# A change to a kernel

A Trainium2 kernel in Tile for eight cores. Each change is traced through the code before it is run; then its result is given, and at the end why.

## The inputs

From the reference program:

~~~python
D_MODEL = 1024
BATCH = 1
SEQ = 256
DEPTH = 2
N_EVEN = (DEPTH + 1) // 2
N_ODD = DEPTH // 2
HEAD_DIM = 64
N_HEADS = D_MODEL // HEAD_DIM
N_KV_HEADS = 4
GROUP = N_HEADS // N_KV_HEADS
Q_WIDTH = N_HEADS * HEAD_DIM
KV_WIDTH = N_KV_HEADS * HEAD_DIM
QKV_WIDTH = Q_WIDTH + 2 * KV_WIDTH
WINDOW = 128
BLOCK = 128
NEG_INF = -1e30
POOL_WINDOWS = (2, 4, 8, 16)
N_POOL_GROUPS = len(POOL_WINDOWS)
POOL_GROUP_DIM = D_MODEL // N_POOL_GROUPS
D_FF = 2816
N_EXPERTS = 8
TOP_K = 2
D_FF_EXPERT = 3584
RMS_EPS = 1e-5
kernel_name = "hybrid_swa_sink_alibi_pool_moe_trunk"
_drawn_inputs = setup_float32
def setup_float32(seed: int = 0) -> dict:
    key = jax.random.key(0)
    ks = jax.random.split(key, 24)
    f32 = jnp.float32
    nrm = lambda k, shape, scale: jax.random.normal(k, shape, f32) * scale
    gain = lambda k, shape: 1.0 + 0.05 * jax.random.normal(k, shape, f32)
    return {
        "x": jax.random.normal(ks[0], (BATCH, SEQ, D_MODEL), f32),
        "attn_norm": gain(ks[1], (N_EVEN, D_MODEL)),
        "attn_w_qkv": nrm(ks[2], (N_EVEN, D_MODEL, QKV_WIDTH), D_MODEL ** -0.5),
        "attn_sinks": nrm(ks[3], (N_EVEN, N_HEADS), 0.5),
        "attn_w_o": nrm(ks[4], (N_EVEN, Q_WIDTH, D_MODEL), Q_WIDTH ** -0.5),
        "ffn_norm": gain(ks[5], (N_EVEN, D_MODEL)),
        "ffn_w_gate": nrm(ks[6], (N_EVEN, D_MODEL, D_FF), D_MODEL ** -0.5),
        "ffn_w_up": nrm(ks[7], (N_EVEN, D_MODEL, D_FF), D_MODEL ** -0.5),
        "ffn_w_down": nrm(ks[8], (N_EVEN, D_FF, D_MODEL), D_FF ** -0.5),
        "pool_norm": gain(ks[9], (N_ODD, D_MODEL)),
        "pool_w": nrm(ks[10], (N_ODD, N_POOL_GROUPS, POOL_GROUP_DIM, POOL_GROUP_DIM), POOL_GROUP_DIM ** -0.5),
        "pool_scale": gain(ks[11], (N_ODD, D_MODEL)),
        "moe_norm": gain(ks[12], (N_ODD, D_MODEL)),
        "moe_w_router": nrm(ks[13], (N_ODD, D_MODEL, N_EXPERTS), D_MODEL ** -0.5),
        "moe_w_gate": nrm(ks[14], (N_ODD, N_EXPERTS, D_MODEL, D_FF_EXPERT), D_MODEL ** -0.5),
        "moe_w_up": nrm(ks[15], (N_ODD, N_EXPERTS, D_MODEL, D_FF_EXPERT), D_MODEL ** -0.5),
        "moe_w_down": nrm(ks[16], (N_ODD, N_EXPERTS, D_FF_EXPERT, D_MODEL), D_FF_EXPERT ** -0.5),
        "final_norm": gain(ks[17], (D_MODEL,)),
    }
def setup_float32(seed=0):
    import zlib
    import numpy as np
    out = dict(_drawn_inputs(seed))
    spreads = {}
    factors = {}
    for name, (base, spread) in spreads.items():
        noise = np.random.default_rng([zlib.crc32(name.encode()), seed]).standard_normal(out[name].shape)
        drawn = base * np.exp(spread * noise) if base else spread * noise
        out[name] = __import__('jax').numpy.asarray(drawn.astype(out[name].dtype))
    for name, factor in factors.items():
        out[name] = (out[name] * factor).astype(out[name].dtype)
    return out
def setup_inputs():
    return {k: jnp.asarray(v).astype(jnp.bfloat16) for k, v in setup_float32(0).items()}
~~~

## The kernel

This version passes the check below.

~~~python
import numpy as np
import ml_dtypes
from concourse import mybir
import concourse.bass as bass
A3 = ("core_a", "core_b", "hbm")
G8 = [list(range(8))]
BF = mybir.dt.bfloat16
F32 = mybir.dt.float32
I32 = mybir.dt.int32
AF = mybir.ActivationFunctionType
OP = mybir.AluOpType
AX = mybir.AxisListType
EPS = 1e-5
REG = ((0, 128), (130, 256))
SCW = 387
def input_shard_spec():
    return {
        "attn_sinks": (None, A3),
        "attn_w_o": (None, None, A3),
        "ffn_w_gate": (None, None, A3),
        "ffn_w_up": (None, None, A3),
        "ffn_w_down": (None, A3, None),
        "moe_w_gate": (None, A3, None, None),
        "moe_w_up": (None, A3, None, None),
        "moe_w_down": (None, A3, None, None),
    }
def _tables():
    q = np.arange(128)[:, None]
    dist = np.zeros((128, SCW), np.float32)
    for b, (c0, n) in enumerate(REG):
        d = b * 128 + q - np.arange(n)[None, :]
        dist[:, c0 : c0 + n] = np.where((d >= 0) & (d < 128), d, 1e33)
    slopes = np.exp2(-8.0 * np.arange(1, 17) / 16).astype(np.float32)
    core = np.zeros((8, 128, 4), np.float32)
    hi = slopes.astype(ml_dtypes.bfloat16).astype(np.float32)
    mix = np.zeros((8, 48, 4, 32), np.float32)
    for r in range(8):
        for hh in range(2):
            core[r, :, 2 * hh] = -hi[2 * r + hh]
            core[r, :, 2 * hh + 1] = hi[2 * r + hh] - slopes[2 * r + hh]
        for g, w in enumerate((2, 4, 8, 16)):
            for t in range(32):
                tok = 32 * r + t
                for j in range(min(w, tok + 1)):
                    mix[r, 16 + t - j, g, t] += 1.0 / min(tok + 1, w)
                mix[r, 16 + t, g, t] -= 1.0
    bf = np.zeros((128, 4, 128), np.float32)
    bf[:, 0, :] = np.eye(128)
    bf[:, 1, :] = np.triu(np.ones((128, 128)), 1)
    bf[:, 2:4, :] = np.arange(256).reshape(1, 2, 128)
    b16 = ml_dtypes.bfloat16
    return dist.astype(b16), core, bf.astype(b16), mix.reshape(8, 48, 128).astype(b16)
def kernel(tc, ins, outs):
    nc = tc.nc
    t_dist, t_core, t_bf, t_mix = _tables()
    d_dist = nc.inline_tensor(t_dist, name="t_dist")
    d_core = nc.inline_tensor(t_core, name="t_core")
    d_bf = nc.inline_tensor(t_bf, name="t_bf")
    d_mix = nc.inline_tensor(t_mix, name="t_mix")
    dve, act, pool, pe, sp_q = nc.vector, nc.scalar, nc.gpsimd, nc.tensor, nc.sync
    seq = []
    pin = tc.keep_in_program_order
    def exchange(dst, src, **kw):
        seq.append(0)
        with tc.collective(replica_groups=G8, shared_outs=[dst], sems=1, stream=f"e{len(seq)}") as cc:
            (r,) = cc.sems
            inc = cc.remote_dma_broadcast_einops(dst, src, remote_sem=r, **kw)
            cc.wait_inc(r, inc, acquire=[dst])
    def rsqrt(out, ms, pinned=True):
        n = out.shape[0]
        ln = act.activation(out=out, in_=ms, func=AF.Ln, bias=eps[0:n, :])
        if pinned:
            pin(ln)
        act.activation(out=out, in_=out, func=AF.Exp, scale=-0.5)
    with tc.sbuf_pool(name="keep", bufs=1) as kp, tc.psum_pool(name="ps", bufs=1) as pp:
        wg = kp.tile([128, 8, 3584], BF, name="wg")
        wu = kp.tile([128, 8, 3584], BF, name="wu")
        cbf = kp.tile([128, 4, 128], BF, name="cbf")
        gain = kp.tile([128, 40], F32, name="gain")
        onesm = kp.tile([128, 128], BF, name="onesm")
        ones1 = kp.tile([128, 128], BF, name="ones1")
        x3T = kp.tile([128, 8, 32], F32, name="x3T")
        eps = kp.tile([128, 1], F32, name="eps")
        ident = cbf[:, 0, :]
        G_FFN, G_POOL, G_MOE, G_FIN, G_SCALE = 0, 8, 16, 24, 32
        def ps(tag, shape, dt, name):
            return pp.tile(shape, dt, tag=tag, name=name)
        def warm(n, rhs):
            for _ in range(n):
                pin(pe.matmul(uqs[1][:, 1, :], lhsT=ones1[:], rhs=rhs, start=True, stop=True))
        def lnexp():
            pin(act.preload_act_table_set("natural_log_exp_and_others"))
        def silu():
            pin(act.preload_act_table_set("silu_and_others"))
        uqs = [ps("ch"[i], [128, 2, 256], F32, f"uq{i}") for i in range(2)]
        with tc.sbuf_pool(name="front", bufs=1) as fp:
            x_sb = fp.tile([128, 2, 1024], BF, name="x_sb", tag="T1")
            xv = ins["x"][0, :, :].rearrange("(t p) f -> p t f", p=128)
            for t in range(2):
                sp_q.dma_start(out=x_sb[:, t, :], in_=xv[:, t, :])
            act.dma_start(out=cbf[:, 0, :], in_=d_bf[:, 0, :])
            graw_a = fp.tile([8, 128], BF, name="graw_a")
            act.dma_start(out=graw_a[:], in_=ins["attn_norm"][0, :].rearrange("(k p) -> k p", p=128))
            wo = fp.tile([128, 8, 128], BF, name="wo")
            sp_q.dma_start(out=wo[:], in_=ins["attn_w_o"][0, :, :].rearrange("(p k) c -> p k c", p=128))
            pid = sp_q.partition_id()
            core = fp.tile([128, 4], F32, name="core")
            sp_q.dma_start(out=core[:], in_=d_core[bass.ds(pid, 1), :, :].rearrange("o p c -> (o p) c"))
            wqkv = fp.tile([128, 8, 320], BF, name="wqkv", tag="W6")
            wv_ = ins["attn_w_qkv"][0, :, :].rearrange("(k p) c -> p k c", p=128)
            sp_q.dma_start(out=wqkv[:, :, 0:128], in_=wv_[:, :, bass.ds(pid * 128, 128)])
            kcol = (pid // 2) * 64
            sp_q.dma_start(out=wqkv[:, :, 128:192], in_=wv_[:, :, bass.ds(kcol + 1024, 64)])
            sp_q.dma_start(out=wqkv[:, :, 256:320], in_=wv_[:, :, bass.ds(kcol + 1280, 64)])
            dist = fp.tile([128, SCW], BF, name="dist")
            pool.dma_start(out=dist[:], in_=d_dist[:, :])
            sink = fp.tile([128, 2], BF, name="sink")
            pool.dma_start(out=sink[:], in_=ins["attn_sinks"][0, :].partition_broadcast(128))
            g_raw = fp.tile([40, 128], BF, name="g_raw")
            for i, n in enumerate(["ffn_norm", "pool_norm", "moe_norm", "final_norm", "pool_scale"]):
                src = ins[n][:] if n == "final_norm" else ins[n][0, :]
                pool.dma_start(out=g_raw[8 * i : 8 * i + 8, :], in_=src.rearrange("(k p) -> k p", p=128))
            pid_pe = pe.partition_id()
            fg = fp.tile([128, 8, 352], BF, name="fg")
            fu = fp.tile([128, 8, 352], BF, name="fu")
            fd = fp.tile([128, 3, 1024], BF, name="fd")
            fuv = ins["ffn_w_up"][0, :, :].rearrange("(k p) c -> p k c", p=128)
            fgv = ins["ffn_w_gate"][0, :, :].rearrange("(k p) c -> p k c", p=128)
            for w, v_ in ((fu, fuv), (fg, fgv)):
                for k in range(0, 8, 4):
                    sp_q.dma_start(out=w[:, k : k + 4, :], in_=v_[:, k : k + 4, :])
            for c in range(2):
                sp_q.dma_start(out=fd[:, c, :], in_=ins["ffn_w_down"][0, c * 128 : (c + 1) * 128, :])
            sp_q.dma_start(out=fd[0:96, 2, :], in_=ins["ffn_w_down"][0, 256:352, :])
            mix = fp.tile([48, 4, 32], BF, name="mix")
            sp_q.dma_start(out=mix[:], in_=d_mix[bass.ds(pid, 1), :, :].rearrange("o p (g t) -> (o p) g t", g=4))
            wp = fp.tile([128, 4, 2, 256], BF, name="wp")
            pwv = ins["pool_w"][0, :, :, :].rearrange("g (c p) d -> p g c d", p=128)
            for g in range(0, 4, 2):
                sp_q.dma_start(out=wp[:, g : g + 2, :, :], in_=pwv[:, g : g + 2, :, :])
            wr = fp.tile([128, 8, 8], BF, name="wr")
            pool.dma_start(out=wr[:], in_=ins["moe_w_router"][0, :, :].rearrange("(k p) e -> p k e", p=128))
            pool.dma_start(out=cbf[:, 1:4, :], in_=d_bf[:, 1:4, :])
            mg = ins["moe_w_gate"][0, 0, :, :].rearrange("(k p) c -> p k c", p=128)
            mu = ins["moe_w_up"][0, 0, :, :].rearrange("(k p) c -> p k c", p=128)
            for j in range(7):
                for w, m_ in ((wg, mg), (wu, mu)):
                    for k in range(8):
                        sp_q.dma_start(out=w[:, k, j * 512 : (j + 1) * 512], in_=m_[:, k, j * 512 : (j + 1) * 512])
            wz = fp.tile([128, 256], BF, name="wz")
            dve.memset(ones1[:], 1.0)
            dve.memset(wz[:], 0.5)
            dve.memset(uqs[1][:], 0.0)
            warm(16, wz[:])
            dve.memset(eps[:], EPS)
            lnexp()
            dve.memset(onesm[:], 1.0 / 1024)
            dve.memset(uqs[0][:], 0.0)
            x1p_ = fp.tile([128, 8, 272], BF, name="x1p_")
            pool.memset(x1p_[:, :, 0:16], 0.0)
            snd = fp.tile([128, 2, 8, 4, 48], BF, name="snd")
            pool.memset(snd[:, :, 0, :, 0:16], 0.0)
            gpa = ps("g", [128, 8], BF, "gpa")
            pe.transpose(gpa[:], graw_a[:], cbf[0:8, 0, 0:8])
            gain_a = fp.tile([128, 8], F32, name="gain_a")
            dve.tensor_copy(out=gain_a[:], in_=gpa[:])
            diag = fp.tile([128, 4, 128], BF, name="diag")
            for i in range(4):
                dve.tensor_scalar(out=diag[:, i, :], in0=ident, scalar1=core[:, i : i + 1], scalar2=None, op0=OP.mult)
            ssq = fp.tile([128, 2], F32, name="ssq")
            rs = fp.tile([128, 2], F32, name="rs")
            junk = [fp.tile([128, 1024], BF, name=f"junk{t}") for t in range(2)]
            xn = fp.tile([128, 2, 1024], BF, name="xn", tag="T2")
            xnT = fp.tile([128, 8, 256], BF, name="xnT", tag="T3")
            act.activation(out=junk[0][:], in_=x_sb[:, 0, :], func=AF.Square, scale=1.0 / 32, accum_out=ssq[:, 0:1])
            dve.scalar_tensor_tensor(out=junk[1][:], in0=x_sb[:, 1, :], scalar=1.0 / 1024, in1=x_sb[:, 1, :], op0=OP.mult, op1=OP.mult, accum_out=ssq[:, 1:2])
            for t in range(2):
                rsqrt(rs[:, t : t + 1], ssq[:, t : t + 1], pinned=False)
                dve.tensor_scalar(out=xn[:, t, :], in0=x_sb[:, t, :], scalar1=rs[:, t : t + 1], scalar2=None, op0=OP.mult)
                xpa = ps("ab"[t], [128, 5, 128], BF, f"xpa{t}")
                xpb = ps("de"[t], [128, 3, 128], BF, f"xpb{t}")
                for k in range(8):
                    pe.transpose(xpa[:, k, :] if k < 5 else xpb[:, k - 5, :], xn[:, t, k * 128 : (k + 1) * 128], ident)
                warm(2 + t, wz[:])
                dve.tensor_tensor(out=xnT[:, 0:5, t * 128 : (t + 1) * 128], in0=xpa[:], in1=gain_a[:, 0:5].unsqueeze(2).to_broadcast([128, 5, 128]), op=OP.mult)
                for k in range(5, 8):
                    act.activation(out=xnT[:, k, t * 128 : (t + 1) * 128], in_=xpb[:, k - 5, :], func=AF.Copy, scale=gain_a[:, k : k + 1])
            dve.tensor_copy(out=wqkv[:, :, 192:256], in_=wqkv[:, :, 128:192])
            qp = ps("f", [128, 256], F32, "qp")
            kpp = ps("g", [128, 256], F32, "kpp")
            vp = ps("d", [128, 2, 64], F32, "vp")
            sps = [ps("ab"[hh], [128, SCW], F32, f"sp{hh}") for hh in range(2)]
            for hh in range(2):
                for i in range(2):
                    pe.matmul(sps[hh][:], lhsT=diag[:, 2 * hh + i, :], rhs=dist[:], start=(i == 0), stop=False)
                for c0, n in REG:
                    pe.matmul(sps[hh][:, c0 + n : c0 + n + 1], lhsT=ident, rhs=sink[:, hh : hh + 1], start=False, stop=False)
            for k in range(8):
                pe.matmul(qp[:], lhsT=wqkv[:, k, 0:128], rhs=xnT[:, k, :], start=(k == 0), stop=(k == 7))
            for k in range(8):
                pe.matmul(kpp[:], lhsT=wqkv[:, k, 128:256], rhs=xnT[:, k, :], start=(k == 0), stop=(k == 7))
            qT = fp.tile([128, 256], BF, name="qT")
            kT = fp.tile([128, 256], BF, name="kT")
            v = fp.tile([128, 2, 64], BF, name="v")
            act.activation(out=qT[:], in_=qp[:], func=AF.Copy, scale=0.125)
            dve.tensor_copy(out=kT[:], in_=kpp[:])
            for t in range(2):
                for k in range(8):
                    pe.matmul(vp[:, t, :], lhsT=xnT[:, k, t * 128 : (t + 1) * 128], rhs=wqkv[:, k, 256:320], start=(k == 0), stop=(k == 7))
            act.copy(out=v[:], in_=vp[:])
            m = fp.tile([128, 2, 2], F32, name="m")
            den = fp.tile([128, 2, 2], F32, name="den")
            oT = fp.tile([128, 256], BF, name="oT")
            for hh in range(2):
                lo = 64 * hh
                sp = sps[hh]
                p = fp.tile([128, SCW], BF, name=f"p{hh}")
                pb = fp.tile([128, 384], BF, name=f"pb{hh}")
                for b, (c0, n) in enumerate(REG):
                    pe.matmul(sp[:, c0 : c0 + n], lhsT=qT[lo : lo + 64, b * 128 : (b + 1) * 128], rhs=kT[lo : lo + 64, 0:n], start=False, stop=(b == 1))
                for b, (c0, n) in enumerate(REG):
                    dve.tensor_reduce(out=m[:, hh, b : b + 1], in_=sp[:, c0 : c0 + n + 1], axis=AX.X, op=OP.max, negate=True)
                    act.activation(out=p[:, c0 : c0 + n + 1], in_=sp[:, c0 : c0 + n + 1], func=AF.Exp, bias=m[:, hh, b : b + 1], accum_out=den[:, hh, b : b + 1])
                dve.reciprocal(out=den[:, hh, :], in_=den[:, hh, :])
                for b, (c0, n) in enumerate(REG):
                    dve.tensor_scalar(out=pb[:, 128 * b : 128 * b + n], in0=p[:, c0 : c0 + n], scalar1=den[:, hh, b : b + 1], scalar2=None, op0=OP.mult)
                ptp = ps("ed"[hh], [128, 3, 128], BF, f"ptp{hh}")
                for i in range(3):
                    pe.transpose(ptp[:, i, :], pb[:, i * 128 : (i + 1) * 128], ident)
                pT = fp.tile([128, 3, 128], BF, name=f"pT{hh}")
                dve.tensor_copy(out=pT[:], in_=ptp[:])
                op_ = ps("fg"[hh], [128, 256], F32, f"op{hh}")
                pe.matmul(op_[lo : lo + 64, 0:128], lhsT=v[:, 0, :], rhs=pT[:, 0, :], start=True, stop=True)
                pe.matmul(op_[lo : lo + 64, 128:256], lhsT=v[:, 0, :], rhs=pT[:, 1, :], start=True, stop=False)
                pe.matmul(op_[lo : lo + 64, 128:256], lhsT=v[:, 1, :], rhs=pT[:, 2, :], start=False, stop=True)
                act.copy(out=oT[lo : lo + 64, :], in_=op_[lo : lo + 64, :])
            oA = fp.tile([128, 8, 256], BF, name="oA", tag="T1b")
            exchange(oA[:], oT[:], repeat="R (a b) f -> S (R a) b f", sizes={"b": 8})
            xop = ps("d", [128, 2, 128], BF, "xop")
            for t in range(2):
                pe.transpose(xop[:, t, :], x_sb[:, t, bass.ds(pid_pe * 128, 128)], ident)
            xoT = fp.tile([128, 256], F32, name="xoT")
            act.copy(out=xoT[:], in_=xop[:].rearrange("p t c -> p (t c)"))
            gp = ps("e", [128, 40], BF, "gp")
            pe.transpose(gp[:], g_raw[:], cbf[0:40, 0, 0:40])
            dve.tensor_copy(out=gain[:], in_=gp[:])
            for w in (fu, fg):
                for k in range(8):
                    dve.tensor_scalar(out=w[:, k, :], in0=w[:, k, :], scalar1=gain[:, G_FFN + k : G_FFN + k + 1], scalar2=None, op0=OP.mult)
            warm(18, oT[:])
            x1p = ps("f", [128, 256], F32, "x1p")
            for r in range(8):
                pe.matmul(x1p[:], lhsT=wo[:, r, :], rhs=oA[:, r, :], start=(r == 0), stop=(r == 7))
            x1s = fp.tile([128, 256], BF, name="x1s")
            dve.tensor_tensor(out=x1s[:], in0=x1p[:], in1=xoT[:], op=OP.add)
            x1A = x1p_[:, :, 16:272]
            exchange(x1A, x1s[:], repeat="R p f -> S p R f")
            for g in range(4):
                for c in range(2):
                    pin(dve.tensor_scalar(out=wp[:, g, c, :], in0=wp[:, g, c, :], scalar1=gain[:, G_POOL + 2 * g + c : G_POOL + 2 * g + c + 1], scalar2=None, op0=OP.mult))
            wrf = fp.tile([128, 8, 8], F32, name="wrf")
            dve.tensor_tensor(out=wrf[:], in0=wr[:], in1=gain[:, G_MOE : G_MOE + 8].unsqueeze(2).to_broadcast([128, 8, 8]), op=OP.mult)
            warm(12, x1s[:])
            sq = fp.tile([128, 8, 256], BF, name="sq", tag="T3")
            act.activation(out=sq[:, 4:8, :], in_=x1A[:, 4:8, :], func=AF.Square)
            dve.tensor_tensor(out=sq[:, 0:4, :], in0=x1A[:, 0:4, :], in1=x1A[:, 0:4, :], op=OP.mult)
            MS = (128, 128, 96)
            gps = [ps(t_, [128, 256], F32, f"gp{i}")[:] for i, t_ in enumerate("bda")]
            ups = [uqs[0][:, 0, :], uqs[1][:, 0, :], ps("e", [128, 256], F32, "up2")[:]]
            msp = ps("g", [128, 256], F32, "msp")[:]
            rsb = fp.tile([128, 256], F32, name="rsb")
            aT = fp.tile([128, 3, 256], BF, name="aT")
            for c in range(3):
                M = MS[c]
                for w, o in ((fu, ups[c]), (fg, gps[c])):
                    for k in range(8):
                        pe.matmul(o[:M, :], lhsT=w[:, k, c * 128 : c * 128 + M], rhs=x1A[:, k, :], start=(k == 0), stop=(k == 7))
                    if c == 0 and w is fu:
                        for k in range(8):
                            pe.matmul(msp, lhsT=onesm[:], rhs=sq[:, k, :], start=(k == 0), stop=(k == 7))
                        rsqrt(rsb[:], msp)
                gs = fp.tile([128, 256], F32, name=f"gs{c}", tag=f"gs{c%2}")
                us = fp.tile([128, 256], F32, name=f"us{c}", tag=f"us{c%2}")
                dve.tensor_tensor(out=us[:M], in0=ups[c][:M], in1=rsb[:M], op=OP.mult)
                dve.tensor_tensor(out=gs[:M], in0=gps[c][:M], in1=rsb[:M], op=OP.mult)
                act.activation(out=gs[:M], in_=gs[:M], func=AF.Silu)
                dve.tensor_tensor(out=aT[:M, c, :], in0=gs[:M], in1=us[:M], op=OP.mult)
            rcv = fp.tile([128, 2, 8, 192], BF, name="rcv", tag="W6")
            dpt = {t_: ps(t_, [128, 256], F32, f"dp{t_}")[:] for t_ in "fgbdea"}
            dps = [dpt["f"], dpt["g"], uqs[0][:, 0, :], dpt["b"], uqs[1][:, 0, :], dpt["d"], dpt["e"], dpt["a"]]
            for k in range(8):
                dp = dps[k]
                for c in range(3):
                    pe.matmul(dp, lhsT=fd[: MS[c], c, k * 128 : (k + 1) * 128], rhs=aT[: MS[c], c, :], start=(c == 0), stop=(c == 2))
                h, kh = k // 4, k % 4
                src = dp.rearrange("p (s t) -> p s t", s=8)
                (dve.tensor_copy if k % 2 == 0 else act.copy)(out=snd[:, h, :, kh, 16:48], in_=src)
                if k % 2 == 1:
                    dve.tensor_copy(out=snd[:, h, 1:8, kh - 1 : kh + 1, 0:16], in_=snd[:, h, 0:7, kh - 1 : kh + 1, 32:48])
                if kh == 3:
                    exchange(rcv[:, h, :, :], snd[:, h, :, :, :].rearrange("p s k t -> p s (k t)"), rearrange="R p S f -> S p R f")
            lnexp()
            x2b = fp.tile([128, 8, 48], BF, name="x2b")
            sq2 = fp.tile([128, 8, 48], BF, name="sq2")
            x2o = fp.tile([128, 8, 32], F32, name="x2o")
            zb = fp.tile([48, 4, 256], BF, name="zb")
            mixs = fp.tile([48, 4, 32], BF, name="mixs")
            warm(14, aT[:, 1, :])
            ms2 = uqs[0][0:48, 1, 0:1]
            for h in range(2):
                x2p = ps("bd"[h], [128, 4, 48], F32, f"x2p{h}")
                if h == 1:
                    warm(3, aT[:, 1, :])
                pin(pe.matmul(x2p[:], lhsT=ident, rhs=x1p_[:, 4 * h : 4 * h + 4, bass.ds(pid_pe * 32, 48)], start=True, stop=False))
                for r in range(8):
                    pin(pe.matmul(x2p[:].rearrange("p k t -> p (k t)"), lhsT=ident, rhs=rcv[:, h, r, :], start=False, stop=(r == 7)))
                dve.tensor_copy(out=x2b[:, 4 * h : 4 * h + 4, :], in_=x2p[:])
                act.activation(out=sq2[:, 4 * h : 4 * h + 4, :], in_=x2b[:, 4 * h : 4 * h + 4, :], func=AF.Square)
                dve.tensor_copy(out=x2o[:, 4 * h : 4 * h + 4, :], in_=x2p[:, :, 16:48])
                for gg in range(2):
                    g = 2 * h + gg
                    z = ps("efga"[g], [48, 256], F32, f"z{g}")
                    for c in range(2):
                        pe.matmul(z[:], lhsT=x2b[:, 2 * g + c, :], rhs=wp[:, g, c, :], start=(c == 0), stop=(c == 1))
                    (dve.tensor_copy if gg == 0 else act.copy)(out=zb[:, g, :], in_=z[:])
                    if g == 2:
                        for k in range(8):
                            pin(pe.matmul(ms2, lhsT=sq2[:, k, :], rhs=onesm[:, 0:1], start=(k == 0), stop=(k == 7)))
            warm(3, aT[:, 1, :])
            rs2 = fp.tile([48, 1], F32, name="rs2")
            rsqrt(rs2[:], ms2)
            dve.tensor_scalar(out=mixs[:], in0=mix[:], scalar1=rs2[:], scalar2=None, op0=OP.mult)
            yp = ps("e", [128, 8, 32], F32, "yp")
            x3g = fp.tile([128, 8, 32], BF, name="x3g")
            sq3 = fp.tile([128, 8, 32], BF, name="sq3")
            for k in range(8):
                pe.matmul(yp[:, k, :], lhsT=zb[:, k // 2, (k % 2) * 128 : (k % 2) * 128 + 128], rhs=mixs[:, k // 2, :], start=True, stop=True)
            warm(6, aT[:, 1, :])
            dve.tensor_tensor(out=x3T[:], in0=yp[:], in1=gain[:, G_SCALE : G_SCALE + 8].unsqueeze(2).to_broadcast([128, 8, 32]), op=OP.mult)
            dve.tensor_tensor(out=x3T[:], in0=x3T[:], in1=x2o[:], op=OP.add)
            act.activation(out=sq3[:], in_=x3T[:], func=AF.Square)
            dve.tensor_tensor(out=x3g[:], in0=x3T[:], in1=gain[:, G_MOE : G_MOE + 8].unsqueeze(2).to_broadcast([128, 8, 32]), op=OP.mult)
            ms3 = ps("b", [32, 1], F32, "ms3")
            for k in range(8):
                pin(pe.matmul(ms3[:], lhsT=sq3[:, k, :], rhs=onesm[:, 0:1], start=(k == 0), stop=(k == 7)))
            rs3 = fp.tile([32, 1], F32, name="rs3")
            rsqrt(rs3[:], ms3[:])
            lgp = ps("g", [32, 8], F32, "lgp")
            for k in range(8):
                pin(pe.matmul(lgp[:], lhsT=x3T[:, k, :], rhs=wrf[:, k, :], start=(k == 0), stop=(k == 7)))
            lg = fp.tile([32, 8], F32, name="lg")
            m8 = fp.tile([32, 8], F32, name="m8")
            ex = fp.tile([32, 8], F32, name="ex")
            dsum = fp.tile([32, 1], F32, name="dsum")
            gates = fp.tile([32, 8, 2], F32, name="gates")
            pin(dve.tensor_scalar(out=lg[:], in0=lgp[:], scalar1=rs3[:], scalar2=None, op0=OP.mult))
            pin(dve.tensor_copy(out=gates[:, :, 1], in_=rs3[:].to_broadcast([32, 8])))
            pin(dve.max(out=m8[:], in_=lg[:]))
            pin(dve.tensor_scalar(out=ex[:], in0=lg[:], scalar1=m8[:, 0:1], scalar2=None, op0=OP.subtract))
            pin(act.activation(out=ex[:], in_=ex[:], func=AF.Exp))
            snd2 = fp.tile([32, 1024], BF, name="snd2", tag="T1")
            tps = [ps("f", [32, 5, 128], BF, "tp0"), ps("a", [32, 3, 128], BF, "tp1")]
            for i, (k0, n) in enumerate(((0, 5), (5, 3))):
                for k in range(n):
                    pin(pe.transpose(tps[i][:, k, :], x3g[:, k0 + k, :], ident))
            pin(dve.tensor_copy(out=snd2[:, 0:640], in_=tps[0][:].rearrange("p k f -> p (k f)")))
            pin(act.copy(out=snd2[:, 640:1024], in_=tps[1][:].rearrange("p k f -> p (k f)")))
            warm(16, aT[:, 1, :])
            pin(dve.scalar_tensor_tensor(out=ex[:], in0=lg[:], scalar=m8[:, 1:2], in1=ex[:], op0=OP.is_ge, op1=OP.mult, accum_out=dsum[:]))
            dve.reciprocal(out=dsum[:], in_=dsum[:])
            dve.tensor_scalar(out=gates[:, :, 0], in0=ex[:], scalar1=dsum[:], scalar2=None, op0=OP.mult)
            hA = kp.tile([128, 2, 1024], BF, name="hA")
            cer = kp.tile([128, 2, 2], F32, name="cer")
            exchange(hA[:], snd2[:], repeat="R (b p) f -> S (R p) b f", sizes={"b": 2})
            exchange(cer[:], gates[:], rearrange="R (b p) S a -> S (R p) b a", sizes={"b": 2})
            ce = cer[:, :, 0]
            silu()
        with tc.sbuf_pool(name="late", bufs=1, reuse_waits="tile") as lp:
            wdt = [lp.tile([128, 8 if i < 3 else 4, 1024], BF, name=f"wd{i}", tag=f"wd{i}") for i in range(4)]
            md = ins["moe_w_down"][0, 0, :, :].rearrange("(k p) c -> p k c", p=128)
            for h in range(4):
                for f in range(0, 28, 2):
                    nc.sync.dma_start(out=wdt[f // 8][:, f % 8 : f % 8 + 2, h * 256 : (h + 1) * 256], in_=md[:, f : f + 2, h * 256 : (h + 1) * 256])
            iota = cbf[:, 2:4, :].rearrange("p a c -> p (a c)")
            mask = lp.tile([128, 2], F32, name="mask")
            maskb = lp.tile([128, 2], BF, name="maskb")
            nc.vector.tensor_scalar(out=maskb[:], in0=ce, scalar1=0.0, scalar2=None, op0=OP.is_gt)
            nc.vector.scalar_tensor_tensor(out=mask[:], in0=ce, scalar=0.0, in1=cer[:, :, 1], op0=OP.is_gt, op1=OP.mult)
            pos = ps("a", [128, 3], F32, "pos")
            nc.tensor.matmul(pos[:, 2:3], lhsT=ones1[:], rhs=maskb[:, 0:1], start=True, stop=False)
            nc.tensor.matmul(pos[:, 2:3], lhsT=ones1[:], rhs=maskb[:, 1:2], start=False, stop=True)
            nc.tensor.matmul(pos[:, 0:1], lhsT=cbf[:, 1, :], rhs=maskb[:, 0:1], start=True, stop=True)
            nc.tensor.matmul(pos[:, 1:2], lhsT=cbf[:, 1, :], rhs=maskb[:, 1:2], start=True, stop=False)
            nc.tensor.matmul(pos[:, 1:2], lhsT=ones1[:], rhs=maskb[:, 0:1], start=False, stop=True)
            warm(6, cbf[:, 2:4, :].rearrange("p a c -> p (a c)"))
            cnt = lp.tile([128, 2], I32, name="cnt")
            nc.vector.tensor_scalar(out=cnt[:, 0:1], in0=pos[:, 2:3], scalar1=1.0, scalar2=None, op0=OP.max)
            poss = lp.tile([128, 3], F32, name="poss")
            nc.vector.tensor_copy(out=poss[:], in_=pos[:])
            S = lp.tile([128, 2, 256], BF, name="S")
            SW = lp.tile([128, 2, 256], BF, name="SW")
            for b in range(2):
                nc.vector.tensor_scalar(out=S[:, b, :], in0=iota, scalar1=poss[:, b : b + 1], scalar2=mask[:, b : b + 1], op0=OP.is_equal, op1=OP.mult)
            nE = nc.values_load(cnt[0:1, 0:1], engines=[nc.tensor.engine, nc.scalar.engine, nc.vector.engine], min_val=1, max_val=256)
            pr, pr2 = nc.tensor.shape_register(0), nc.tensor.shape_register(1)
            ar, vr = nc.scalar.shape_register(0), nc.vector.shape_register(0)
            nc.tensor.move_shape([pr], [[(1, nE)]])
            nc.tensor.move_shape([pr2], [[(1, ((nE + 127) // 256) * 255 + 1)]])
            nc.scalar.move_shape([ar], [[(1, nE), (256, 2)]])
            nc.vector.move_shape([vr], [[(1, nE), (256, 2)]])
            def mm(o, lhsT, rhs, reg, **kw):
                nc.tensor.matmul(o.shape_from_register(reg), lhsT=lhsT, rhs=rhs.shape_from_register(reg), **kw)
            hT = lp.tile([128, 8, 256], BF, name="hT")
            for i in range(4):
                hp = ps("defg"[i], [128, 2, 256], F32, f"hp{i}")
                for j in range(2):
                    k = 2 * i + j
                    for b in range(2):
                        mm(hp[:, j, :], hA[:, b, k * 128 : (k + 1) * 128], S[:, b, :], pr, start=(b == 0), stop=(b == 1))
                if i % 2 == 0:
                    nc.vector.tensor_copy(out=hT[:, 2 * i : 2 * i + 2, :].shape_from_register(vr), in_=hp[:].shape_from_register(vr))
                else:
                    nc.scalar.activation(out=hT[:, 2 * i : 2 * i + 2, :].shape_from_register(ar), in_=hp[:].shape_from_register(ar), func=AF.Copy)
            for b in range(2):
                nc.vector.tensor_scalar(out=SW[:, b, :], in0=iota, scalar1=poss[:, b : b + 1], scalar2=cer[:, b, 0:1], op0=OP.is_equal, op1=OP.mult)
            aE = lp.tile([128, 28, 256], BF, name="aE")
            St = lp.tile([128, 2, 8, 2, 16], BF, name="St")
            gqs = [ps("ab"[i], [128, 2, 256], F32, f"gq{i}") for i in range(2)]
            sils = [lp.tile([128, 2, 256], F32, name=f"sil{i}") for i in range(2)]
            for i in range(2):
                nc.gpsimd.memset(sils[i][:], 0.0)
            for j in range(14):
                gq, uq, sil = gqs[j % 2], uqs[j % 2], sils[j % 2]
                for w, o in ((wg, gq), (wu, uq)):
                    for i in range(2):
                        f = 2 * j + i
                        for k in range(8):
                            mm(o[:, i, :], w[:, k, f * 128 : (f + 1) * 128], hT[:, k, :], pr, start=(k == 0), stop=(k == 7))
                nc.scalar.activation(out=sil[:].shape_from_register(ar), in_=gq[:].shape_from_register(ar), func=AF.Silu)
                nc.vector.tensor_tensor(out=aE[:, 2 * j : 2 * j + 2, :], in0=sil[:], in1=uq[:], op=OP.mult)
                if j == 1:
                    stp = ps("d", [128, 2, 2, 128], BF, "stp")
                    for h in range(2):
                        for b in range(2):
                            pe.transpose(stp[:, h, b, :], SW[:, b, h * 128 : (h + 1) * 128], ident)
                    for h in range(2):
                        act.copy(out=St[:, h, :, :, :].rearrange("p s b t -> p b s t"), in_=stp[:, h, :, :].rearrange("p b (s t) -> p b s t", s=8))
            yT = wg[:, :, 0:256]
            ys = [wg[:, :, 512:640], wu[:, :, 1024:1152]]
            pool.memset(yT, 0.0)
            vr2 = dve.shape_register(1)
            dve.move_shape([vr2], [[(1, nE)]])
            cut = ((0, 6), (6, 8))
            snd3 = [wu[:, :, 256 * h : 256 * h + 32 * (b - a)] for h, (a, b) in enumerate(cut)]
            rcv3 = [wu[:, :, 512 + 256 * h : 512 + 256 * h + 32 * (b - a)] for h, (a, b) in enumerate(cut)]
            lnexp()
            def turn(q):
                for h in range(2):
                    tpp = ps("dg"[h], [128, 2, 128], BF, f"tpp{q}_{h}")
                    for j in range(2):
                        pe.transpose(tpp[:, j, :], yT[:, 2 * q + j, h * 128 : (h + 1) * 128], ident)
                    (dve.tensor_copy if h == 0 else act.copy)(out=ys[h][:, 2 * q : 2 * q + 2, :], in_=tpp[:])
            def scatter(q):
                for j in range(2):
                    k = 2 * q + j
                    zp = uqs[j][:, 0, :]
                    pe.matmul(zp, lhsT=ys[0][:, k, :], rhs=St[:, 0, :, :, :].rearrange("p s b t -> p (s b t)"), start=True, stop=False)
                    mm(zp, ys[1][:, k, :], St[:, 1, :, :, :].rearrange("p s b t -> p (s b t)"), pr2, start=False, stop=True)
                for j in range(2):
                    k = 2 * q + j
                    h = 0 if k < 6 else 1
                    kl = k - cut[h][0]
                    dst = snd3[h][:, :, kl * 32 : (kl + 1) * 32]
                    src = uqs[j][:, 0, :].rearrange("p (s t) -> p s t", s=8)
                    (dve.tensor_copy if j == 0 else act.copy)(out=dst, in_=src)
            def wd(f, c0, n):
                return wdt[f // 8][:, f % 8, c0 : c0 + n]
            for q in range(3):
                yps = [ps(("ab", "ef")[q % 2][j], [128, 256], F32, f"yt{q}_{j}") for j in range(2)]
                for f in range(28):
                    for j in range(2):
                        k = 2 * q + j
                        mm(yps[j][:], wd(f, k * 128, 128), aE[:, f, :], pr, start=(f == 0), stop=(f == 27))
                    if f == 4 and q > 0:
                        turn(q - 1)
                    if f == 12 and q > 0:
                        scatter(q - 1)
                for j in range(2):
                    dve.tensor_copy(out=yT[:, 2 * q + j, :].shape_from_register(vr2), in_=yps[j][:].shape_from_register(vr2))
            yq = [ps("ef"[h], [128, 256], F32, f"yq{h}") for h in range(2)]
            dve.memset(yq[1][:], 0.0)
            for f in range(28):
                pe.matmul(yq[0][:], lhsT=aE[:, f, 0:128], rhs=wd(f, 768, 256), start=(f == 0), stop=(f == 27))
                mm(yq[1][:], aE[:, f, 128:256], wd(f, 768, 256), pr2, start=(f == 0), stop=(f == 27))
                if f == 8:
                    turn(2)
                if f == 15:
                    scatter(2)
            exchange(rcv3[0], snd3[0], rearrange="R p S f -> S p R f")
            dve.tensor_copy(out=ys[0][:, 6:8, :], in_=yq[0][:].rearrange("p (k c) -> p k c", k=2))
            act.copy(out=ys[1][:, 6:8, :], in_=yq[1][:].rearrange("p (k c) -> p k c", k=2))
            scatter(3)
            exchange(rcv3[1], snd3[1], rearrange="R p S f -> S p R f")
            identf = lp.tile([128, 128], F32, name="identf")
            dve.tensor_copy(out=identf[:], in_=ident)
            sq4 = lp.tile([128, 8, 32], BF, name="sq4")
            x4g = lp.tile([128, 8, 32], BF, name="x4g")
            otp = [ps("dg"[i], [32, 4, 128], BF, f"otp{i}") for i in range(2)]
            flat = "p k t -> p (k t)"
            a, b = cut[0]
            x4p0 = ps("b", [128, b - a, 32], F32, "x4p0")
            x4 = lp.tile([128, 6, 32], F32, name="x4")
            for r in range(8):
                mmi = pe.matmul(x4p0[:].rearrange(flat), lhsT=ident, rhs=rcv3[0][:, r, :], start=(r == 0), stop=(r == 7))
                if r == 0:
                    pin(mmi)
            dve.tensor_tensor(out=x4[:], in0=x4p0[:], in1=x3T[:, a:b, :], op=OP.add)
            act.activation(out=sq4[:, a:b, :], in_=x4[:], func=AF.Square)
            dve.tensor_tensor(out=x4g[:, a:b, :], in0=x4[:], in1=gain[:, G_FIN + a : G_FIN + b].unsqueeze(2).to_broadcast([128, b - a, 32]), op=OP.mult)
            a, b = cut[1]
            x4p1 = [ps(t_, [128, b - a, 32], F32, f"x4p1{t_}") for t_ in "ef"]
            for o in x4p1:
                pin(pe.matmul(o[:].rearrange(flat), lhsT=identf[:], rhs=x3T[:, a:b, :].rearrange(flat), start=True, stop=False))
            for k in range(6):
                pe.transpose(otp[k // 4][:, k % 4, :], x4g[:, k, :], ident)
            warm(4, St[:, 0, :, :, :].rearrange("p s b t -> p (s b t)"))
            for o in x4p1:
                for r in range(8):
                    pe.matmul(o[:].rearrange(flat), lhsT=ident, rhs=rcv3[1][:, r, :], start=False, stop=(r == 7))
            act.activation(out=sq4[:, a:b, :], in_=x4p1[0][:], func=AF.Square)
            dve.tensor_tensor(out=x4g[:, a:b, :], in0=x4p1[1][:], in1=gain[:, G_FIN + a : G_FIN + b].unsqueeze(2).to_broadcast([128, b - a, 32]), op=OP.mult)
            for k in range(a, b):
                pe.transpose(otp[k // 4][:, k % 4, :], x4g[:, k, :], ident)
            ms4 = uqs[0][0:32, 1, 0:1]
            for k in range(8):
                pe.matmul(ms4, lhsT=sq4[:, k, :], rhs=onesm[:, 0:1], start=(k == 0), stop=(k == 7))
            rs4 = lp.tile([32, 1], F32, name="rs4")
            rsqrt(rs4[:], ms4)
            os_ = [lp.tile([32, 512], BF, name=f"os{h}") for h in range(2)]
            oF = [wg[0:32, :, 1024 + 512 * h : 1536 + 512 * h] for h in range(2)]
            dve.tensor_scalar(out=os_[0][:], in0=otp[0][:].rearrange("p k f -> p (k f)"), scalar1=rs4[:], scalar2=None, op0=OP.mult)
            act.activation(out=os_[1][:], in_=otp[1][:].rearrange("p k f -> p (k f)"), func=AF.Copy, scale=rs4[:])
            ov = outs[0][0, :, :].rearrange("(r p) f -> p r f", p=32)
            for h in range(2):
                exchange(oF[h], os_[h][:], repeat="R p f -> S p R f")
                (sp_q if h == 0 else act).dma_start(out=ov[:, :, 512 * h : 512 * h + 512], in_=oF[h])
~~~

## The check

Each version is built for the chip and then run in the instruction-level simulator with its race detector on. The run must end, and the outputs must be finite and agree with the reference within bounds. A version can fail by a data race, a semaphore race, a deadlock, NaN or inf, wrong values, a read of memory that it has not written, or a refusal by the build. The simulator fills memory that was never written with NaN and refuses most reads of bytes that still belong to an earlier tile. Tile gives a tile its slot at its first write; tiles of one tag take their slots in the order in which the code first writes them, while other ready work may be reordered; a deadlock over slots is found when the kernel is built. The race detector takes semaphore waits and drains, with what follows from them, as order. Queue order serves between TensorE's matmuls and transposes, except in the row-tile case below; on another engine it does not order a compute instruction's write after an earlier compute instruction's read, whatever the distance. It also counts as data races, when nothing orders them, two engines on one PSUM bank and 32-partition quadrant, reads included; two matmuls from different row tiles of one tiling mode into one bank and quadrant; and two Pool instructions in which different Q7 cores both read or both write the same 16 partitions, the cores being counted from each operand's start partition. A wait on an engine's compute instruction covers its earlier compute instructions. Most reads of SBUF or PSUM bytes last written under another tensor's name are refused, padding included.

## Change 1, to the kernel above

~~~diff
--- before.py
+++ after.py
@@ -103,6 +103,10 @@
             act.dma_start(out=graw_a[:], in_=ins["attn_norm"][0, :].rearrange("(k p) -> k p", p=128))
             wo = fp.tile([128, 8, 128], BF, name="wo")
             sp_q.dma_start(out=wo[:], in_=ins["attn_w_o"][0, :, :].rearrange("(p k) c -> p k c", p=128))
+            fg = fp.tile([128, 8, 352], BF, name="fg")
+            fu = fp.tile([128, 8, 352], BF, name="fu")
+            fuv = ins["ffn_w_up"][0, :, :].rearrange("(k p) c -> p k c", p=128)
+            sp_q.dma_start(out=fu[:, 0:2, :], in_=fuv[:, 0:2, :])
             pid = sp_q.partition_id()
             core = fp.tile([128, 4], F32, name="core")
             sp_q.dma_start(out=core[:], in_=d_core[bass.ds(pid, 1), :, :].rearrange("o p c -> (o p) c"))
@@ -121,14 +125,11 @@
                 src = ins[n][:] if n == "final_norm" else ins[n][0, :]
                 pool.dma_start(out=g_raw[8 * i : 8 * i + 8, :], in_=src.rearrange("(k p) -> k p", p=128))
             pid_pe = pe.partition_id()
-            fg = fp.tile([128, 8, 352], BF, name="fg")
-            fu = fp.tile([128, 8, 352], BF, name="fu")
             fd = fp.tile([128, 3, 1024], BF, name="fd")
-            fuv = ins["ffn_w_up"][0, :, :].rearrange("(k p) c -> p k c", p=128)
             fgv = ins["ffn_w_gate"][0, :, :].rearrange("(k p) c -> p k c", p=128)
-            for w, v_ in ((fu, fuv), (fg, fgv)):
-                for k in range(0, 8, 4):
-                    sp_q.dma_start(out=w[:, k : k + 4, :], in_=v_[:, k : k + 4, :])
+            for w, v_, ks in ((fu, fuv, (2, 5, 8)), (fg, fgv, (0, 4, 8))):
+                for k, k1 in zip(ks, ks[1:]):
+                    sp_q.dma_start(out=w[:, k:k1, :], in_=v_[:, k:k1, :])
             for c in range(2):
                 sp_q.dma_start(out=fd[:, c, :], in_=ins["ffn_w_down"][0, c * 128 : (c + 1) * 128, :])
             sp_q.dma_start(out=fd[0:96, 2, :], in_=ins["ffn_w_down"][0, 256:352, :])
@@ -481,6 +482,8 @@
                     for j in range(2):
                         k = 2 * q + j
                         mm(yps[j][:], wd(f, k * 128, 128), aE[:, f, :], pr, start=(f == 0), stop=(f == 27))
+                    if q == 2 and f >= 14 and f % 2:
+                        warm(1, hT[:, 0, :])
                     if f == 4 and q > 0:
                         turn(q - 1)
                     if f == 12 and q > 0:
@@ -492,9 +495,9 @@
             for f in range(28):
                 pe.matmul(yq[0][:], lhsT=aE[:, f, 0:128], rhs=wd(f, 768, 256), start=(f == 0), stop=(f == 27))
                 mm(yq[1][:], aE[:, f, 128:256], wd(f, 768, 256), pr2, start=(f == 0), stop=(f == 27))
-                if f == 8:
+                if f == 6:
                     turn(2)
-                if f == 15:
+                if f == 12:
                     scatter(2)
             exchange(rcv3[0], snd3[0], rearrange="R p S f -> S p R f")
             dve.tensor_copy(out=ys[0][:, 6:8, :], in_=yq[0][:].rearrange("p (k c) -> p k c", k=2))
@@ -523,7 +526,7 @@
                 pin(pe.matmul(o[:].rearrange(flat), lhsT=identf[:], rhs=x3T[:, a:b, :].rearrange(flat), start=True, stop=False))
             for k in range(6):
                 pe.transpose(otp[k // 4][:, k % 4, :], x4g[:, k, :], ident)
-            warm(4, St[:, 0, :, :, :].rearrange("p s b t -> p (s b t)"))
+            warm(6, St[:, 0, :, :, :].rearrange("p s b t -> p (s b t)"))
             for o in x4p1:
                 for r in range(8):
                     pe.matmul(o[:].rearrange(flat), lhsT=ident, rhs=rcv3[1][:, r, :], start=False, stop=(r == 7))
~~~

### Trace

1. The hunks in order.
- Hunk 1: the `fg`, `fu` and `fuv` lines move up, and `fu[:, 0:2, :]` is loaded on SP before `pid`.
- Hunk 2: the old definitions go; the load loop takes k edges (2, 5, 8) for `fu` and (0, 4, 8) for `fg`.
- Hunk 3: in the down-projection loop, at `q == 2` and odd `f >= 14`, `warm(1, hT[:, 0, :])` is added. It touches PSUM `uqs[1][:, 1, :]`, `ones1` and `hT`.
- Hunk 4: `turn(2)` moves from f = 8 to 6 and `scatter(2)` from f = 15 to 12. These touch tags "d" and "g", `ys`, `uqs[j][:, 0, :]` and `snd3`.
- Hunk 5: the warm count over `St` goes from 4 to 6.

2. Hunks 1 and 2: is every byte of `fu` and `fg` still loaded exactly once? For `fu`, the early DMA covers k = 0 and 1. `zip((2,5,8),(5,8))` then gives 2:5 and 5:8, so 0 to 7 is complete without overlap. For `fg`, 0:4 and 4:8 are complete. `fuv[:, 0:2, :]` has shape [128, 2, 352], the same as its destination. Both tiles have tags of their own and unchanged sizes, so the space total does not move. `fuv` is assigned before its use, and `fgv` still stands before the loop. The first consumer is the scaling `dve.tensor_scalar(out=w[:, k, :], ...)` much later; it reads the same tiles by name, and Tile orders it behind each DMA. No wait in the text counted these DMAs, so having one more of them disturbs nothing.

3. Hunk 3, the operand shapes. `warm` issues `pe.matmul(uqs[1][:, 1, :], lhsT=ones1[:], rhs=rhs, start=True, stop=True)`. `ones1` is [128, 128] BF, memset whole, and lives in the keep pool. `hT` is `lp.tile([128, 8, 256], BF)`, so `hT[:, 0, :]` is a plain [128, 256] view. The output is 256 fp32 columns of one bank, from column 256 of that bank. The shapes are legal for TensorE. The added trips are f = 15, 17, 19, 21, 23, 25 and 27, seven matmuls.

4. Hunk 3, the bank: does `start=True` spoil an open group? The Trainium skill's PSUM page says such a matmul clears the written bits of the whole 2 KiB bank on the quadrants written. The other user of this bank is `scatter(1)`, at f = 12 of q = 2, on `uqs[1][:, 0, :]`. Its pair, start then stop, is issued in full before f = 15, and the data are left alone by a bit clear. The accumulating `yps` of q = 2 have tags "a" and "b" (`("ab", "ef")[0]`), which are other banks. ScalarE's copy of `uqs[1][:, 0, :]` shares the bank with the warm; it is a TensorE–ScalarE pair within one tensor, which Tile serializes by bank. `scatter(2)` at f = 12 of the next loop opens its own group with start. This side holds.

5. Hunk 3, the operand's bytes: who writes `hT[:, 0, 0:256]` before f = 15? The only writers are in the loop over i. For i = 0 it is `nc.vector.tensor_copy(out=hT[:, 0:2, :].shape_from_register(vr), in_=hp[:].shape_from_register(vr))`. `vr` is set by `nc.vector.move_shape([vr], [[(1, nE), (256, 2)]])`, which is nE columns with step 1, twice at pitch 256. So columns 0 to nE - 1 of k = 0 are written, and columns nE to 255 are not. No memset of `hT` is printed, in contrast with `sils[i]`, `yT` and `yq[1]`, each of which is memset before a partial write.

6. Can nE be 256 everywhere, which would close the question? nE is loaded from `cnt[0:1, 0:1]`, the number of tokens with a positive gate for this core's expert, floored at 1. The gates keep the top 2 of 8 via `op0=OP.is_ge` against `m8[:, 1:2]`. 256 tokens × 2 = 512 assignments over eight cores, about 64 each barring ties. At least one core has nE at or below 64, so there some 192 columns of `hT[:, 0, :]` are unwritten by `hT`.

7. Did earlier reads of `hT` keep within nE? The gate and up matmuls go through `mm(o[:, i, :], w[...], hT[:, k, :], pr, ...)`, where `rhs.shape_from_register(reg)` cuts the read to nE columns. The new `warm` takes the full 256 with no register. It is therefore the first read of the tail.

8. What do those tail bytes hold? The late pool is opened after the front pool closes. `wdt` takes 3 × 16 KiB + 8 KiB = 56 KiB. Small tiles and `S` and `SW` (1 KiB each) come next, then `hT` at 4 KiB. The front pool's tiles (`x_sb`, `wqkv`/`rcv`, `fg`, `fu`, `fd`, `wp`, `x1p_`, `snd`, the junk pair, `xn`, `xnT`, `oA`, the `gs`/`us` tiles and the rest) come to roughly 80 KiB. The `hT` bytes thus probably lie over front tiles, and a read of them is refused as last written under another name. The exact placement is not printed. If some byte was never written, it is NaN-filled and the read is of unwritten memory. Either way the read itself is the fault. The product lands in `uqs[1][:, 1, :]`, which nothing reads afterwards, so the outputs would not show it.

9. Hunk 4: is `yT[:, 4:6, :]` ready at f = 6? Its copies from `yps` are traced before the final loop, and `pool.memset(yT, 0.0)` fills the tail, so `turn(2)` reads whole, written bytes. `scatter(2)` at f = 12 reads `ys[h][:, 4:6, :]`, which `turn(2)` wrote at f = 6. The new tpp tiles take tags "d" and "g" after the previous tpp tiles, in the same code order as before. The `yq` banks "e" and "f" are untouched.

10. Hunk 5: `St` is written whole by j = 1's two copies, [128, 8, 2, 16] per h. Two more reads of `St[:, 0]`, 256 columns, meet only written data. They start a group in `uqs[1]` after `scatter(3)`, whose copies Tile serializes by bank.

11. Weighing: the loads, the retimed turns and the extra `St` warms raise nothing. The unregistered read of `hT[:, 0, :]` reaches columns nE to 255 that no line writes under that name, on at least one core under any schedule. The forecast is a refused read of stale or unwritten memory at the first added warm, f = 15 of q = 2. NaN in the scratch bank is the lesser alternative.

Verdict before the run: it reads memory that it has not written, or goes out of bounds (chance of passing: 4 in 100).

### Result

The version read memory that it had not written, or went out of bounds.

~~~text
concourse.bass_interp.WorkerFailure: Worker process crashed during simulation: 1 (exit code 1), 2 (exit code 1), 3 (exit code 1), 4 (exit code 1), 5 (exit code 1), 6 (exit code 1), 7 (exit code 1), 8 (exit code 1)
Worker 1 raised RuntimeError: Attempt to read data for sbuf tensor hT_985 (id: 92) accessed memory that's potentially conflicting with
- qT_386 (line 203, id: 39)
- sq_541 (line 265, id: 55)
(The other workers' errors are in this exception's `raised`, and on stderr.)
~~~

## Trying a fix

Steps 5 to 8 found it: worker 1's refused read of hT_985 is the unregistered `warm(1, hT[:, 0, :])`, over bytes of `qT_386` and `sq_541`. The warm needs 256 fully written columns; `aE[:, 0, :]` has them from a whole-width write and needs no memset. No other added read overruns.

~~~diff
--- before.py
+++ after.py
@@ -484,5 +484,5 @@
                         mm(yps[j][:], wd(f, k * 128, 128), aE[:, f, :], pr, start=(f == 0), stop=(f == 27))
                     if q == 2 and f >= 14 and f % 2:
-                        warm(1, hT[:, 0, :])
+                        warm(1, aE[:, 0, :])
                     if f == 4 and q > 0:
                         turn(q - 1)
~~~

At j = 0 `dve.tensor_tensor` writes all 256 columns of `aE[:, 0, :]`, from `sil` and `uq` tiles that were memset whole, so the seven warms read finite, written data. Shapes and space stay as they were. The remaining risk is a second fault hidden by the crash: a warm scheduled between the two matmuls of `scatter(1)` in the same bank, or the earlier `turn(2)`. Both are unlikely: by step 4 the pair of `scatter(1)` is issued in full before f = 15, and by step 9 `turn(2)` reads whole, written bytes. Chance of passing: 91 in 100.

The patched version passed the check.

The run confirms that the refused read of `hT` is gone and that no second fault hid behind it; the patched version was not run on a chip. The patch cures the fault: all seven warms stay, now on a tile written whole, and nothing of the change is given up. No other printed place needs the same mend. The moved loads, the retimed turns and the longer `St` warm passed together, so none is proven alone.

## Why change 1 failed

The check refuses most reads of bytes last written under another tensor's name, a plain matmul's among them, so a matmul's read must keep to what its own tile has had written. Before the change, `mm` cut the moving operand to nE through `pr`, and nothing read the tail of `hT`.

On a chip the stale values would enter only `uqs[1][:, 1, :]`, which nothing reads afterwards; matmul columns are separate, and `scatter(2)` writes other columns with `start=True`. By the code, only the checker objects (not run on a chip).

The trace in hindsight. The forecast was right. Steps 5 to 7 decided it: the register-cut writer, nE of at most 64 on some core, and the uncut new read. Step 8's guess that the bytes lie over front tiles rested on an unprinted placement; the message bears it out, so the refusal is for stale bytes and not NaN.

Step 8's "roughly 80 KiB" is fair: the larger front tiles come to about 63 KiB and the remaining printed small ones to about 20 KiB, so the total is about 83 KiB before any padding.

To carry over. When a filler matmul is given a new operand, check that its full extent was written under that name; a tile filled through a shape register is written only up to the runtime count.
